# A change to a kernel

A Trainium2 kernel in Tile. Each change is traced through the code before it is run; then its result is given, and at the end why.

## The inputs

From the reference program:

~~~python
D_MODEL = 1024
BATCH = 1
SEQ = 256
DEPTH = 1
CHUNK = 64
P_DIM = 256
SB_HEAD_DIM = 64
SB_WIDTH = 3 * D_MODEL // 8
SB_HEADS = SB_WIDTH // SB_HEAD_DIM
SB_QBLOCK = 128
ML_HEADS = 4
ML_WIDTH = 3 * D_MODEL // 8
ML_HEAD_DIM = ML_WIDTH // ML_HEADS
CONV_K = 4
SGU_WIDTH = D_MODEL - SB_WIDTH - ML_WIDTH
SGU_GROUPS = 4
SGU_GROUP_DIM = SGU_WIDTH // SGU_GROUPS
SGU_BLOCK = 128
IN_SPLITS = (SB_WIDTH, SB_WIDTH, SB_WIDTH, ML_WIDTH, ML_WIDTH, ML_WIDTH, ML_WIDTH, ML_HEADS, ML_HEADS, SGU_WIDTH, SGU_WIDTH)
N_IN = 3 * SB_WIDTH + 4 * ML_WIDTH + 2 * ML_HEADS + 2 * SGU_WIDTH
N_GROUPS = 4
EXPERTS_PER_GROUP = 8
N_EXPERTS = N_GROUPS * EXPERTS_PER_GROUP
TOP_K = 2
D_EXPERT = D_MODEL // 4
MOE_BLOCK = 512
EPS = 1e-6
F32 = jnp.float32
CONV_WIDTH = D_MODEL
CONV_TAPS = 31
DIFF_HEADS = 8
DIFF_HEAD_DIM = 64
DIFF_V_DIM = 2 * DIFF_HEAD_DIM
QK_WIDTH = DIFF_HEADS * 2 * DIFF_HEAD_DIM
ATTN_WIDTH = DIFF_HEADS * DIFF_V_DIM
ROPE_THETA = 500000.0
Q_BLOCK = 128
TOP_K_2 = 8
def setup_inputs(seed=0):
    out = dict(first_inputs(seed))
    for name, value in second_inputs(seed + 1).items():
        if name != "x":
            out[name + "_2"] = value
    return out
def setup_inputs(seed=0):
    import zlib
    import numpy as np
    out = dict(_drawn_inputs(seed))
    spreads = {}
    factors = {'conv_b': 3.664,
     'igate_b': 46.644,
     'sgu_ln_b': 3.869,
     'router_gb': 3.415,
     'router_eb': 2.961,
     'ple_norm_g': 2.904,
     'norm1_g_2': 2.667,
     'conv_dw_b_2': 4.176,
     'conv_ln_g_2': 3.118,
     'conv_ln_b_2': 7.364,
     'b_pw2_2': 5.397,
     'q_norm_g_2': 4.268,
     'k_norm_g_2': 5.502,
     'lambda_q1_2': 124.96,
     'lambda_k1_2': 124.312,
     'lambda_q2_2': 7.469,
     'lambda_k2_2': 4.346,
     'subln_g_2': 2.757}
    for name, (base, spread) in spreads.items():
        noise = np.random.default_rng([zlib.crc32(name.encode()), seed]).standard_normal(out[name].shape)
        drawn = base * np.exp(spread * noise) if base else spread * noise
        out[name] = __import__('jax').numpy.asarray(drawn.astype(out[name].dtype))
    for name, factor in factors.items():
        out[name] = (out[name] * factor).astype(out[name].dtype)
    return out
~~~

## The kernel

This version passes the check below. Parts that the changes do not touch are left out, as marked.

~~~python
from contextlib import ExitStack
import concourse.bass as bass
import concourse.tile as tile
from concourse import mybir
from concourse._compat import with_exitstack
F32 = mybir.dt.float32
F32R = mybir.dt.float32r
BF16 = mybir.dt.bfloat16
I32 = mybir.dt.int32
AF = mybir.ActivationFunctionType
OP = mybir.AluOpType
AX = mybir.AxisListType
# ... lines 13 to 25 left out
D = 1024
EPS = 1e-6
BIG = 1e30
NOT_IN = 512.0
PAD = -1e38
RING = 6
EXTRA = (2, 3, 3)
# ... lines 33 to 38 stand in the diff
MAGIC = 12582912.0
INV_FREQ = [500000.0 ** (-2.0 * j / 16) for j in range(8)]
SHAPES = {
    "p64": [(0, 0, 64, 0), (1, 64, 64, 0)],
    "q32": [(i, 32 * i, 32, 0) for i in range(4)],
# ... lines 44 to 50 left out
def plan(nfix, kinds, ranks):
# ... lines 52 to 54 left out
    for kind in kinds:
# ... lines 56 to 59 left out
        elif kind == "M":
            groups += [(q, "d211")]
            place += [next(ranks["D"])] + [next(ranks["E"]) for _ in range(2)]
        elif kind == "B":
            groups += [(q, "s128")]
            place += [next(ranks["B"])]
        elif kind == "C":
            groups += [(q, "m96")]
            place += [next(ranks["C"]), next(ranks["E"])]
        elif kind == "D":
            groups += [(q, "p64")]
            place += [next(ranks["D"]) for _ in range(2)]
        else:
            groups += [(q, "q32")]
            place += [next(ranks["E"]) for _ in range(4)]
# ... lines 75 to 78 left out
GROUPS1, PLACE1 = plan(NFIX[32], "EDEEEEE", {"D": range(2), "E": range(2, 26)})
GROUPS2, PLACE2 = plan(NFIX[64], "MMDMMCDMAMDCMCDMCDBMCCCE",
                       {"A": [0], "B": [1], "C": range(2, 10), "D": range(10, 29), "E": range(29, 58)})
def tables():
    import numpy as np
    p = np.arange(128)
    cols, where = [], {}
    def put(name, a):
        a = np.asarray(a, np.float32)
        a = np.broadcast_to(a, (128, a.shape[-1])) if a.ndim == 1 else a
        where[name] = (sum(c.shape[1] for c in cols), a.shape[1])
        cols.append(a)
    for sh, segs in SHAPES.items():
# ... lines 92 to 95 left out
        put("t" + sh, t)
        put("m" + sh, m)
    for E, groups, place in ((32, GROUPS1, PLACE1), (64, GROUPS2, PLACE2)):
        e = np.arange(E)
        fixed = e < NFIX[E]
        put(f"place{E}", np.array(place))
        put(f"kmul{E}", np.where(fixed, 0, 64))
        put(f"kadd{E}", np.where(fixed, -1 - e, 63 - e))
        pe = np.minimum(p, E - 1)
        put(f"kmulc{E}", np.where(fixed, 0, 64)[pe][:, None])
        put(f"kaddc{E}", np.where(fixed, -1 - e, 63 - e)[pe][:, None])
        put(f"ecol{E}", pe[:, None])
# ... lines 108 to 113 left out
        put(f"cap{E}", cap)
        put(f"mem{E}", mem)
    return np.ascontiguousarray(np.concatenate(cols, axis=1)), where
MIXED2 = [(nm, j) for names, js in (("qkv", (0,)), ("qkv", (1,)), (("ga",), (0, 1)), ("qkv", (2,)), ("qkv", (3,)),
                                    (("gc",), range(4)), (("ga",), (2, 3))) for j in js for nm in names]
class Stream:
    def __init__(self, nc, pool, n):
        self.nc, self.rings = nc, [(pool, n, [], 1 << 30)]
        self.todo, self.idx = [], {}
        self.tiles, self.issued, self.limit = {}, 0, 1 << 30
        self.freed = set()
    def add(self, key, src, shape):
        self.idx[key] = len(self.todo)
        self.todo.append((key, src, shape))
    def extra(self, pool, n, last):
        self.rings.append((pool, n, [], self.idx[last]))
        self.pump()
    def pump(self):
        while self.issued < min(len(self.todo), self.limit):
# ... lines 133 to 137 left out
            key, src, shape = self.todo[self.issued]
# ... lines 139 to 146 left out
            used.append(self.issued)
            self.issued += 1
    def get(self, key):
        assert self.idx[key] < self.issued, key
        return self.tiles[key]
    def free(self, *keys):
        for k in keys:
            self.tiles.pop(k)
            self.freed.add(self.idx[k])
        self.pump()
# ... lines 157 to 159 left out
def two_blocks(ctx, tc, I, out):
    nc = tc.nc
    V, S, P, PE = nc.vector, nc.scalar, nc.gpsimd, nc.tensor
    def l0(name):
        a = I[name]
        return a[0]
    ring_p = ctx.enter_context(tc.tile_pool(name="ring", bufs=RING, reuse_waits="tile"))
    cst = ctx.enter_context(tc.tile_pool(name="cst", bufs=1, reuse_waits="tile"))
    res = ctx.enter_context(tc.tile_pool(name="res", bufs=1, reuse_waits="tile"))
    sm = ctx.enter_context(tc.tile_pool(name="sm", bufs=3, reuse_waits="tile"))
    gd = ctx.enter_context(tc.tile_pool(name="gd", bufs=1, space=bass.MemoryType.DRAM, reuse_waits="tile"))
    ps_w = ctx.enter_context(tc.tile_pool(name="ps_w", bufs=4, space=PSUM, reuse_waits="tile"))
    ctx.enter_context(tc.manual_schedule())
    def wk(shape, name="wk", dt=F32):
        return ps_w.tile(shape, dt, name=name, tag="wk")
# ... lines 175 to 180 left out
    def fk(shape, name="fk"):
        return banks["f"].tile(shape, F32, name=name, tag="fk")
    def ak(shape, name="ak"):
        return banks["a"].tile(shape, F32, name=name, tag="ak")
    st = Stream(nc, ring_p, RING)
# ... lines 186 to 194 stand in the diff
        st.add(("sq", j), cols(w_in, 256 * j, 256), (8, 256))
    st.add(("va", 0), cols(w_in, 768, 256), (8, 256))
# ... lines 197 to 212 stand in the diff
    def expert(w, q, eng=mybir.EngineType.SP):
        if q < NFIX[w.shape[0]]:
            return w[q]
        e = nc.values_load(order[w.shape[0]][0:1, q:q + 1], engines=[eng], min_val=0, max_val=w.shape[0] - 1)
        return w[bass.ds(e, 1)].rearrange("a r c -> (a r) c")
# ... lines 218 to 224 left out
    def down_of(name, q, k, f, last):
        if not last:
            return st.get((name, q))[:, k, 512 * f:512 * f + 512]
        return st.get((name, q - q % 4 + 2 * f + q % 4 // 2))[:, 2 * (q % 2) + k]
    keys1 = []
    for q0, sh in GROUPS1:
        if len(keys1) == len(GROUPS1) - 1:
            st.add(("pp", 0), l0("ple_proj_w").rearrange("(k p) c -> p k c", p=128), (2, 1024))
        qs = range(q0, q0 + SHAPES[sh][-1][0] + 1)
        keys1.append([[(n, q) for n in "gu" for q in qs], [("d", q) for q in qs]])
# ... lines 235 to 239 left out
    st.limit = st.idx[("g", NFIX[32])]
    for j in range(4):
        st.add(("pg", j), cols(l0("ple_gate_w"), 256 * j, 256), (8, 256))
    add_ada(3)
    w_in2 = l0("w_in_2")
    for j in range(4):
        st.add(("cb", j), cols(w_in2, 1024 + 256 * j, 256), (8, 256))
        st.add(("ca", j), cols(w_in2, 256 * j, 256), (8, 256))
    for nm, j in MIXED2:
        c0 = {"q": 2048, "k": 3072, "v": 4096, "gc": 5120, "ga": 6144}[nm]
        st.add((nm, j), cols(w_in2, c0 + 256 * j, 256), (8, 256))
    for m in (4, 5):
        add_ada(m)
    for nm, w in (("pw", "w_pw2_2"), ("wo2", "w_out_2")):
        for j in range(4):
            st.add((nm, j), l0(w).rearrange("(k p) c -> p k c", p=128)[:, :, 256 * j:256 * j + 256], (8, 256))
    w_gu, w_dn = l0("w_exp_gu_2"), l0("w_exp_down_2")
    w_sh = {"gu": l0("w_sh_gu_2"), "dn": l0("w_sh_down_2")}
# ... lines 258 to 266 left out
    for q0, sh, *again in GROUPS2:
        qs = range(q0 + len(again), q0 + SHAPES[sh][-1][0] + 1)
        keys2.append([[("gu", q, j) for j in range(2) for q in qs], [("dn", q) for q in qs]])
# ... lines 270 to 274 left out
    for i, g in enumerate(GROUPS2[:-1]):
        if len(GROUPS2[i + 1]) > 2:
            (gu, dn), (gu1, dn1) = keys2[i], keys2[i + 1]
            n, n1 = len(gu) // 2, len(gu1) // 2
            keys2[i], keys2[i + 1] = [[], []], [gu[:n] + gu1[:n1] + gu[n:] + gu1[n1:], dn + dn1]
# ... lines 280 to 285 stand in the diff
    def load(name, shape, src):
        t = cst.tile(shape, F32, name=name)
        P.dma_start(out=t, in_=src)
        return t
    def kcol(name):
        return l0(name).rearrange("(p k) -> p k", k=8)
# ... lines 292 to 294 left out
    t1 = ph.enter_context(tc.tile_pool(name="t1", bufs=2, reuse_waits="tile"))
    split = {}
    split["pool"] = ph.enter_context(tc.tile_pool(name="split1", bufs=AHEAD + 1, reuse_waits="tile"))
    mid_st, early = ph.enter_context(ExitStack()), ph.enter_context(ExitStack())
# ... lines 299 to 304 stand in the diff
    ident = cst.tile([128, 128], F32, name="ident")
    V.tensor_scalar(ident, jp, 0.0, None, op0=OP.is_equal)
    gn1 = load("gn1", [128, 8], kcol("norm1_g"))
# ... lines 308 to 314 stand in the diff
        P.tensor_scalar(t[:, :n], ms, scale, EPS, op0=OP.mult, op1=OP.add)
        P.tensor_tensor(dst, t[:, :n], halfneg[:, :n], op=OP.pow)
    def mean_sq(pool, ms, x, n):
        j = pool.tile([128, D], BF16, name="junk", tag="junk")
        S.activation(j[:, :n], x[:, 0], AF.Square, scale=float(n) ** -0.5, accum_out=ms[:, 0:1])
        j2 = pool.tile([128, D], BF16, name="junk2", tag="junk2")
# ... lines 321 to 331 left out
    def normed(pool, x, name, sq=None, tag="xp", junk=None, r=None):
        if r is None:
            r = inv_rms(pool, x, sq, junk)
        xp = pool.tile([128, 2, 8, 128], F32, name=name, tag=tag, bufs=1)
        for k in (0, 4):
            for tt in range(2):
                src = x[:, tt].rearrange("t (p k) -> t k p", k=8)[:, k:k + 4]
                if tt == 0:
                    V.tensor_scalar(xp[:, tt, k:k + 4], src, r[:, 0:1], None, op0=OP.mult)
                else:
                    S.activation(xp[:, tt, k:k + 4], src, AF.Copy, scale=r[:, 1:2])
        return xp
    def inv_rms(pool, x, sq=None, junk=None):
        ms = sm.tile([128, 2], F32, name="ms")
        if sq is None:
            mean_sq(junk or pool, ms, x, D)
# ... lines 348 to 350 left out
        rsqrt_small(r, ms, 1.0 if sq is None else 1.0 / D, 2)
        return r
    def turned(xp, ks=range(8)):
        for k in ks:
            ps = wk([128, T], "tr")
            for tt in range(2):
                PE.transpose(ps[:, 128 * tt:128 * tt + 128], xp[:, tt, k, :], ident)
            yield k, ps
    def to_T(xp, dst, g, b=None):
        for k, ps in turned(xp):
# ... lines 361 to 372 left out
    def to_parts(xp, x, g=None, ks=range(8)):
        for k, ps in turned(xp, ks):
            if g is None:
                S.activation(x[0][:, k], ps, AF.Copy)
                V.tensor_tensor(x[1][:, k], ps, x[0][:, k].bitcast(F32), op=OP.subtract)
            else:
                S.activation(x[0][:, k], ps, AF.Copy, scale=g[:, k:k + 1])
                V.scalar_tensor_tensor(x[1][:, k], ps, g[:, k:k + 1], x[0][:, k].bitcast(F32),
                                       op0=OP.mult, op1=OP.subtract)
    todo = []
    def fill(n=1):
        for _ in range(min(n, len(todo))):
            for prep, _ in todo[:AHEAD + 1]:
                prep()
            todo.pop(0)[1]()
            tick()
    def ready(n, eng):
        split["eng"] = eng
        for prep, _ in todo[:n]:
# ... lines 392 to 394 left out
    def defer(n, fn):
        later.append([n, fn])
# ... lines 397 to 402 left out
    def settle():
        while later:
            later.pop(0)[1]()
    def piece(prep, run):
        state = []
        def once():
            if not state:
                state.append(prep())
        todo.append((once, lambda: run(state[0])))
    def parts(w, free=None):
# ... lines 413 to 416 left out
        split.get("eng", V).tensor_tensor(lo, w, hi.bitcast(F32), op=OP.subtract)
        if free:
            st.free(free)
        return hi, lo
    def dense(key, evac, mms, bank=fk):
        ps = []
        def run(w, i):
            if i == 0:
                ps.append(bank([128, 2, 256]))
            mms(ps[0], w, i)
            if i == 1:
                evac(ps[0])
        return [(lambda i=i: parts(st.get(key)[:, 4 * i:4 * i + 4], key if i == 1 else None), lambda w, i=i: run(w, i))
                for i in range(2)]
    def queue(*pieces):
        for p in pieces:
            piece(*p)
    def crossed(a, b, *rest):
        return [a[0], b[0], a[1], b[1]] + [p for r in rest for p in r]
    def dense_tok(x, key, n, evac, bank=fk):
        def mms(ps, w, i):
            for tt in range(2):
                for k in range(4):
                    xs = [x[j][:, 4 * i + k, 128 * tt:128 * tt + 128] for j in range(2)]
                    for m, (a, b) in enumerate(((0, 0), (1, 0), (0, 1))):
                        PE.matmul(ps[:, tt, :n], lhsT=xs[a], rhs=w[b][:, k], skip_group_check=True,
                                  start=(i + tt + k + m == 0), stop=(i == 1 and k == 3 and m == 2))
        return dense(key, lambda ps: evac(ps[:, :, :n]), mms, bank)
    def dense_feat(x, key, m, nb, evac):
        def mms(ps, w, i):
            for b in range(nb):
                for k in range(4):
                    for z, (a, c) in enumerate(((0, 0), (0, 1), (1, 0))):
                        PE.matmul(ps[:m, b], lhsT=w[a][:, k, m * b:m * b + m], rhs=x[c][:, 4 * i + k],
# ... lines 451 to 459 stand in the diff
    wsl = e1.tile([128, 4, 128], F32, name="wsl")
    P.dma_start(out=wsl, in_=l0("sgu_w").rearrange("g t s -> t g s"))
    bsl = e1.tile([4, 128], F32, name="bsl")
    P.dma_start(out=bsl, in_=l0("sgu_b"))
    ifb = a1.tile([8, 1], F32, name="ifb")
    P.dma_start(out=ifb[0:4], in_=l0("igate_b").rearrange("(p k) -> p k", k=1))
    P.dma_start(out=ifb[4:8], in_=l0("fgate_b").rearrange("(p k) -> p k", k=1))
    where = tables()[1]
    tab = [cst.tile(list(I["tables"].shape), F32, name="tab")]
    P.dma_start(out=tab[0], in_=I["tables"])
    def iotas(pool):
        tab[1:] = [pool.tile([128, T], F32, name="iot"), pool.tile([128, 64], F32, name="iot0")]
        P.iota(tab[1], pattern=[[1, T]], base=0, channel_multiplier=0, allow_small_or_imprecise_dtypes=True)
        P.iota(tab[2], pattern=[[1, 64]], base=-int(NOT_IN), channel_multiplier=0, allow_small_or_imprecise_dtypes=True)
# ... lines 474 to 480 left out
    gcat = cst.tile([128, 8], F32, name="gcat")
    for k, n, nm in ((0, 3, "sb_out_g"), (3, 2, "sgu_out_g"), (5, 3, "mnorm_g")):
        P.dma_start(out=gcat[:, k:k + n], in_=l0(nm).rearrange("(k p) -> p k", p=128))
    P.tensor_scalar(gcat[:, 5:8], gcat[:, 5:8], 0.5, None, op0=OP.mult)
    gn2 = load("gn2", [128, 8], kcol("norm2_g"))
    gple = load("gple", [128, 8], kcol("ple_norm_g"))
    gn1b = load("gn1b", [128, 8], kcol("norm1_g_2"))
    gn2b = load("gn2b", [128, 8], kcol("norm2_g_2"))
    bada = load("bada", [128, 6, 8], l0("b_ada_2").rearrange("(m p k) -> p m k", p=128, k=8))
    rw1 = cst.tile([128, 8, 64], F32, name="rw1", tag="rw")
    P.memset(rw1, 0.0)
    P.dma_start(out=rw1[:, :, 0:4], in_=l0("router_gw").rearrange("(p k) c -> p k c", k=8))
    P.dma_start(out=rw1[:, :, 12:44], in_=l0("router_ew").rearrange("(p k) c -> p k c", k=8))
    rb1 = cst.tile([128, 44], F32, name="rb1")
    P.memset(rb1[:, 4:12], PAD)
    P.dma_start(out=rb1[:, 0:4], in_=bcast_rows(l0("router_gb")))
    P.dma_start(out=rb1[:, 12:44], in_=bcast_rows(l0("router_eb")))
# ... lines 498 to 504 left out
    guv = e1.tile([128, 2, 2, 256], F32, name="guv")
    cin = e1.tile([96, 8, 3 + T], F32, name="cin")
# ... lines 507 to 517 left out
    def put_va(ps):
        S.activation(vaT, ps[:, 0], AF.Copy)
        defer(1, turn_va)
# ... lines 521 to 525 left out
    def put_vo(j, ps):
# ... lines 527 to 529 left out
        elif j == 1:
# ... lines 531 to 535 left out
    def gates(w):
        ps = wk([8, T], "if")
        for k in range(8):
            for m, (a, b) in enumerate(((0, 0), (0, 1), (1, 0))):
                PE.matmul(ps, lhsT=w[a][:, k], rhs=xs[b][:, k], start=(k + m == 0), stop=(k == 7 and m == 2))
        V.tensor_scalar(zrow, ps, ifb, None, op0=OP.add)
        defer(1, turn_gates)
    def turn_gates():
        ps = wk([128, 2, 8], "if")
# ... lines 545 to 551 left out
        V.tensor_tensor(lo, wif, hi.bitcast(F32), op=OP.subtract)
        return hi, lo
    def put_cv(j, ps):
        S.activation(cin[:, 2 * j:2 * j + 2, 3:], ps, AF.Copy)
        for i in (2 * j, 2 * j + 1):
            V.tensor_scalar(cacc[:, i], cin[:, i, 3:], cvT[:, i, 3:4], cvT[:, i, 4:5], op0=OP.mult, op1=OP.add)
        for tap in range(3):
            for i in (2 * j, 2 * j + 1):
                V.scalar_tensor_tensor(cacc[:, i], cin[:, i, tap:tap + T], cvT[:, i, tap:tap + 1],
# ... lines 561 to 566 stand in the diff
        queue(*dense_feat(xs, ("sq", j), 128, 2, lambda ps, j=j: put_sq(j, ps)))
    queue(*dense_tok(xs, ("va", 0), 256, lambda ps: V.tensor_copy(va[:, :, 0:256], ps)))
    queue(*dense_feat(xs, ("va", 1), 128, 1, put_va))
# ... lines 570 to 581 stand in the diff
    V.tensor_scalar(negge, jp, 0.0, -BIG, op0=OP.is_le, op1=OP.mult)
    neggt = cst.tile([128, 128], BF16, name="neggt")
    V.tensor_scalar(neggt, jp, 0.0, -BIG, op0=OP.is_lt, op1=OP.mult)
    neglt = cst.tile([128, 128], BF16, name="neglt")
    V.tensor_scalar(neglt, jp, 0.0, -BIG, op0=OP.is_gt, op1=OP.mult)
    mlt = cst.tile([128, 128], F32, name="mlt")
    V.tensor_scalar(mlt, jp, 0.0, None, op0=OP.is_gt)
    onesb = cst.tile([128, 128], BF16, name="onesb")
    V.memset(onesb, 1.0)
    zerob = cst.tile([128, 128], BF16, name="zerob")
    V.memset(zerob, 0.0)
    rank_in = cst.tile([128, T], BF16, name="rank_in")
    V.memset(rank_in[:, 128:T], 1.0)
    V.scalar_tensor_tensor(rank_in[:, 0:128], ident, -NOT_IN, mlt, op0=OP.mult, op1=OP.add)
    twice = cst.tile([128, 64], F32, name="twice")
    V.tensor_tensor(twice, ident[:, 0:64], ident[:, 64:128], op=OP.add)
    nge = cst.tile([128, 128], F32, name="nge")
    V.tensor_scalar(nge, jp, 0.0, -1.0, op0=OP.is_le, op1=OP.mult)
    nle = cst.tile([128, 128], F32, name="nle")
    V.tensor_scalar(nle, jp, 0.0, -1.0, op0=OP.is_ge, op1=OP.mult)
    nones = cst.tile([128, 128], F32, name="nones")
    V.memset(nones, -1.0)
    fill(8)
    wsT = e1.tile([128, 4, 128], F32, name="wsT")
    ps = wk([128, 4, 128], "ws")
# ... lines 607 to 610 left out
    ps = wk([128, 4], "bs")
    PE.transpose(ps, bsl, ident[0:4, 0:4])
    bsT = e1.tile([128, 4], F32, name="bsT")
    V.tensor_copy(bsT, ps)
    fill(2)
    yp = a1.tile([128, 2, 8, 128], F32, name="yp", tag="xp")
# ... lines 617 to 621 left out
    def sgu_a():
        mu = e1.tile([128, 8], F32, name="mu")
        V.tensor_reduce(mu, vg, axis=AX.X, op=OP.add)
        V.tensor_scalar(mu, mu, -1.0 / 64, None, op0=OP.mult)
        V.tensor_tensor(vg, vg, mu[:, :, None].to_broadcast([128, 8, 64]), op=OP.add)
        vsq = e1.tile([128, 8, 64], F32, name="vsq", tag="junk2")
        S.activation(vsq, vg, AF.Square)
        vv = a1.tile([128, 8], F32, name="vv")
        V.tensor_reduce(vv, vsq, axis=AX.X, op=OP.add)
        vr = e1.tile([128, 8], F32, name="vr")
        rsqrt_small(vr, vv, 1.0 / 64, 8)
        sg["vr"] = vr
    def sgu_b():
        V.tensor_tensor(vg, vg, sg["vr"][:, :, None].to_broadcast([128, 8, 64]), op=OP.mult)
        P.tensor_tensor(vt, vt, sgul[:, 0:1].to_broadcast([128, 2, 256]), op=OP.mult)
        P.tensor_tensor(vt, vt, sgul[:, 1:2].to_broadcast([128, 2, 256]), op=OP.add)
    def sgu_c():
# ... lines 639 to 641 left out
        yc = e1.tile([128, 4, 2, 64], F32, name="yc", tag="wsl")
        V.tensor_tensor(yc, px, bsT[:, :, None, None].to_broadcast([128, 4, 2, 64]), op=OP.add)
        yct = e1.tile([128, 2, 4, 64], F32, name="yct")
# ... lines 645 to 647 left out
        mean_sq(e1, ms, yct.rearrange("p t g c -> p t (g c)"), 256)
# ... lines 649 to 658 left out
        S.activation(lt, lt, AF.Exp, scale=-1.0)
        S.activation(lt, lt, AF.Ln, bias=1.0)
        V.scalar_tensor_tensor(lf, zf, 0.0, lt, op0=OP.min, op1=OP.subtract)
# ... lines 662 to 685 left out
        V.tensor_tensor(nm, nFs, negM, op=OP.add)
# ... lines 687 to 697 left out
    pya = [ak([128, 384], "pya") for _ in range(2)]
    sb = {}
    def sb_a(hd):
# ... lines 701 to 708 left out
        S.activation(e, e, AF.Exp, scale=-1.0)
        S.activation(e, e, AF.Ln, bias=1.0)
        sp = t1.tile([128, 3, 128], F32, name="sb_sp", bufs=3)
        V.scalar_tensor_tensor(sp, z, 0.0, e, op0=OP.max, op1=OP.add)
        V.tensor_tensor(sp[:, 0::2], sp[:, 0::2], mlt[:, None, :].to_broadcast([128, 2, 128]), op=OP.mult)
# ... lines 714 to 716 left out
        PE.matmul(z, lhsT=nge, rhs=sp, start=False, stop=False, skip_group_check=True)
# ... lines 718 to 722 left out
        sb[hd] = a
    def sb_c(hd):
        a = sb.pop(hd)
        v0, v1 = va[:, 0, 64 * hd:64 * hd + 64], va[:, 1, 64 * hd:64 * hd + 64]
        PE.matmul(pya[0][:, 64 * hd:64 * hd + 64], lhsT=a[:, 0], rhs=v0, start=True, stop=True)
# ... lines 728 to 770 stand in the diff
        pw = wk([128, 3, 128], "pw")
        sel = ident[0:4, hd:hd + 1].to_broadcast([4, 128])
        PE.matmul(pw[:, 0:2], lhsT=sel, rhs=gt["negM"], start=True, stop=False, skip_group_check=True)
        PE.matmul(pw[:, 2], lhsT=sel, rhs=gt["negM"][:, 128:256], start=False, stop=False, skip_group_check=True)
        PE.matmul(pw[:, 0], lhsT=identb, rhs=neggt, start=False, stop=False, skip_group_check=True)
        PE.matmul(pw[:, 2], lhsT=identb, rhs=neggt, start=False, stop=True, skip_group_check=True)
# ... lines 777 to 781 left out
        S.activation(wd[:, 0:2], pw[:, 0:2], AF.Exp, bias=gt["gcol"][:, 0, hd:hd + 1])
        S.activation(wd[:, 2], pw[:, 2], AF.Exp, bias=gt["gcol"][:, 1, hd:hd + 1])
# ... lines 784 to 786 left out
    def ml_b(hd):
        sw = mm.pop(hd)
        if not pn:
            pn.extend(ak([128, 4, 97], "pn") for _ in range(2))
# ... lines 791 to 794 left out
    wo = [dense_tok(ys, ("wo", j), 256, lambda ps, j=j: put_wo(j, ps), bank=fk if j < 2 else ak) for j in range(4)]
# ... lines 796 to 799 left out
    def put_ya():
        ms = sm.tile([128, 2], F32, name="ms")
        j1 = m1.tile([128, D], BF16, name="junk", tag="junk")
        for tt in range(2):
            S.activation(j1[:, :384], pya[tt], AF.Square, scale=384.0 ** -0.5, accum_out=ms[:, tt:tt + 1])
        r = sm.tile([128, 2], F32, name="rstd")
        rsqrt_small(r, ms, 1.0, 2)
# ... lines 807 to 813 stand in the diff
                fill()
        S.preload_act_table_set("natural_log_exp_and_others")
    def next_ring(old, name, n, stack, last):
        old.close()
        pool = tc.tile_pool(name=name, bufs=n, side="right", reuse_waits="tile")
        st.extra(stack.enter_context(pool), n, last)
    fill(2)
    sgu_a()
    fill(1)
    silu()
# ... lines 824 to 830 stand in the diff
            sb_a(i)
        if i == 6:
            S.preload_act_table_set("exp_and_others")
            S.activation(osig, osig, AF.Tanh, scale=0.5)
        if 6 <= i:
            ml_a(i - 6)
        fill()
        if 0 <= i - 8:
# ... lines 839 to 845 stand in the diff
        if i in also:
            also[i]()
        if i == 7:
            put_ya()
            next_ring(mid_st, "ring1c", EXTRA[2], last_ring, ("d", 25))
        if i == 8:
            queue(*[w[0] for w in wo])
    ml_b(2)
    ml_b(3)
    to_parts(yp, ys, gcat, range(5))
    hb = [t1.tile([128, 4, 96], F32, name="hb", tag="sb_e") for _ in range(2)]
    hsq = [t1.tile([128, 4, 96], F32, name="hsq", tag="sb_sp", bufs=3) for _ in range(2)]
# ... lines 858 to 863 left out
    for tt in range(2):
        V.tensor_tensor(hb[tt], pn[tt][:, :, 0:96], den[:, tt, :, None].to_broadcast([128, 4, 96]), op=OP.mult)
        S.activation(hsq[tt], hb[tt], AF.Square)
    fill(len(todo) - 2)
# ... lines 868 to 871 left out
    for tt in range(2):
        V.tensor_tensor(hb[tt], hb[tt], hr[:, tt, :, None].to_broadcast([128, 4, 96]), op=OP.mult)
        V.scalar_tensor_tensor(mixed(tt, 5, 3), osig[:, tt], 1.0, hb[tt].rearrange("t g c -> t (g c)"),
                               op0=OP.add, op1=OP.mult)
    fill(2)
    ada2 = ada(2, wk)
    queue(*ada2[:2])
    to_parts(yp, ys, gcat, range(5, 8))
    queue(*[w[1] for w in wo])
    queue(*ada2[2:])
    fill(len(todo) - 2)
    next_ring(ph, "ring1d", 1, last_ring, ("d", 25))
    dp.close()
    def tok_parts(xp, hi, lo):
        P.tensor_copy(hi[:, 1], xp[:, 1])
        P.tensor_tensor(lo[:, 1], xp[:, 1], hi[:, 1].bitcast(F32), op=OP.subtract)
        S.activation(hi[:, 0], xp[:, 0], AF.Copy)
        V.tensor_tensor(lo[:, 0], xp[:, 0], hi[:, 0].bitcast(F32), op=OP.subtract)
    def start_y(y):
        for tt in range(2):
            for f in range(2):
                PE.matmul(y[tt][f], lhsT=zerob, rhs=onesb[:, None, :].to_broadcast([128, 4, 128]), start=True, stop=False,
                          skip_group_check=True)
    def router(pool, xT, w):
        ps = wk([128, T], "rt")
# ... lines 897 to 922 left out
        ps = wk([128, 2, 64], "pos")
# ... lines 924 to 931 left out
    def sorted_experts(k, tp, E, ng, pos_e, posT_e, selb, W_e, limit):
# ... lines 933 to 963 left out
        st.limit = limit
# ... lines 965 to 983 left out
        pw = wk([128, 512], "wq")
        for tt in range(2):
            PE.transpose(pw[0:E, 128 * tt:128 * tt + 128], W_e[:, tt], ident)
        WT = tp.tile([E, T], F32, name="WT", tag="hh", bufs=1)
        V.tensor_copy(WT, pw[0:E, 0:256])
        yield r
        pw = wk([128, 512], "wq")
        for tt in range(2):
            PE.matmul(pw[:, E * tt:E * tt + E], lhsT=WT[:, 128 * tt:128 * tt + 128], rhs=perm, start=True, stop=True)
        W = k.tile([128, 2, E], F32, name="Wq")
        V.tensor_copy(W, pw[:, 0:2 * E].rearrange("p (a b) -> p a b", a=2))
        r.update(pos=pos, posT=posT, cnt=cnt, flag=flag, W=W)
        yield r
    def moe(E, k_pool, tp, groups, xhi, xlo, pos_e, posT_e, selb, W_e, gc, bc, y, gate_of, up_of, gu_of, down_of, keys,
# ... lines 998 to 1013 left out
        def dispatch(s):
            d = tp.tile([128, 2, 256], F32R, name="disp")
            for j in range(2):
                for qi, off, w, base in SG[2 * s + j]:
                    q = groups[2 * s + j][0] + qi
                    V.tensor_tensor(d[:, :, 128 * j + off:128 * j + off + w],
                                    (iot if s else tab[2])[:, None, base:base + w].to_broadcast([128, 2, w]),
                                    (so["pos"] if s else pos_e)[:, :, q:q + 1].to_broadcast([128, 2, w]), op=OP.is_equal)
# ... lines 1022 to 1034 left out
        def dispT(g):
# ... lines 1036 to 1039 left out
            for qi, off, w, base in SG[g]:
                PE.matmul(ps[off:off + w, 0:256], lhsT=identb[:E, q0 + qi:q0 + qi + 1].to_broadcast([E, w]),
# ... lines 1042 to 1053 left out
        def gate_up(g, between=lambda: None):
# ... lines 1055 to 1057 left out
            if gu_of:
                for k in range(8):
# ... lines 1060 to 1063 left out
                    if k == 3:
                        st.free(*keys(g)[0][:len(keys(g)[0]) // 2])
            else:
                for part, of in ((0, gate_of), (1, up_of)):
# ... lines 1068 to 1073 left out
                    if part == 0:
                        st.free(*keys(g)[0][:len(keys(g)[0]) // 2])
            GU[g] = ps
        def act(g):
            ps = GU.pop(g)
            sg = tp.tile([128, 256], F32, name="sg", bufs=1)
            S.activation(sg, ps[:, 0:256], AF.Silu)
# ... lines 1081 to 1085 left out
        def trans(g):
            hh = GU.pop(g)
# ... lines 1088 to 1119 left out
        def spill(e, base, room):
# ... lines 1121 to 1125 left out
            V.scalar_tensor_tensor(d, so["pos"][:, :, e:e + 1].to_broadcast([128, 2, 64]), -float(base),
                                   iot[:, None, 0:64].to_broadcast([128, 2, 64]), op0=OP.add, op1=OP.is_equal)
# ... lines 1128 to 1132 left out
            PE.matmul(pd[:, 0:256], lhsT=identb[:E, e:e + 1].to_broadcast([E, 128]), rhs=so["posT"], start=True, stop=True)
# ... lines 1134 to 1136 left out
            V.tensor_tensor(xg, ps, gc[:, :, None].to_broadcast([128, 8, 64]), op=OP.mult)
            if bc is not None:
                V.tensor_tensor(xg, xg, bc[:, :, None].to_broadcast([128, 8, 64]), op=OP.add)
# ... lines 1140 to 1148 left out
            S.activation(sg[64:128], pu[0:64, 0:256], AF.Silu)
# ... lines 1150 to 1198 left out
        for g in range(NG):
# ... lines 1200 to 1209 left out
            st.free(*keys(g)[0][len(keys(g)[0]) // 2:])
# ... lines 1211 to 1222 left out
            st.free(*keys(g)[1])
# ... lines 1224 to 1238 left out
        P.dma_start(out=t, in_=src)
        return t
    def load_pre():
        pre["rw2"] = cst.tile([128, 8, 64], F32, name="rw2", tag="rw")
        P.dma_start(out=pre["rw2"], in_=l0("w_router_2").rearrange("(p k) c -> p k c", k=8))
        stage = pr.tile([128, D], F32, name="stage", tag="finalg")
        pre["pin"] = stage[:, 0:512].rearrange("t (a c) -> t a c", a=2)
        P.dma_start(out=pre["pin"], in_=I["p"][0, 0].rearrange("(a t) c -> t a c", a=2))
        crow = pr.tile([34, D], F32, name="crow", tag="pT")
        P.dma_start(out=crow[0:31], in_=l0("conv_dw_2"))
# ... lines 1249 to 1253 left out
        for i, nm in enumerate(("q_norm_g_2", "k_norm_g_2")):
            P.dma_start(out=pre["qkg"][:, i], in_=bcast_rows(l0(nm)[0:16]))
            for m in range(2):
                P.dma_start(out=pre["gturn"][64 * m:64 * m + 64, i:i + 1], in_=l0(nm).rearrange("(p k) -> p k", k=1))
        pre["sub"] = prload("sub", [128, 128], bcast_rows(l0("subln_g_2")))
        pre["lam4"] = stage[:, 512:768].rearrange("t (a c) -> t a c", a=4)
        for i, nm in enumerate(("lambda_q1_2", "lambda_k1_2", "lambda_q2_2", "lambda_k2_2")):
            P.dma_start(out=pre["lam4"][:, i], in_=bcast_rows(l0(nm)))
        pre["posi"] = pr.tile([128, 2], I32, name="posi")
        P.dma_start(out=pre["posi"], in_=l0("positions_2").rearrange("(a t) -> t a", a=2))
    def pre_a():
        dwT = pr.tile([128, 8, 34], F32, name="dwT")
        ps = wk([128, 8, 34], "dw")
# ... lines 1267 to 1270 left out
        ps = wk([128, 2, T], "tr")
# ... lines 1272 to 1288 left out
    def pre_b():
# ... lines 1290 to 1307 left out
        for which in range(2):
            for i, (t, g) in enumerate(((1, 0), (0, 1), (1, 1), (0, 0))):
                V.tensor_tensor(rope[:, which, i], scs[:, t],
                                pre["qkg"][:, which, None, 8 * g:8 * g + 8].to_broadcast([128, 2, 8]), op=OP.mult)
# ... lines 1312 to 1314 left out
        pre["finalg"] = pr.tile([128, D], F32, name="finalg", tag="finalg")
        P.dma_start(out=pre["finalg"], in_=bcast_rows(I["final_g"]))
# ... lines 1317 to 1323 left out
    tp = ph.enter_context(tc.tile_pool(name="moe1_t", bufs=2, reuse_waits="tile"))
# ... lines 1325 to 1332 left out
    xp = normed(tp, h, "xp2", hsum, "xg0")
# ... lines 1334 to 1336 left out
    to_T(xp, xT2, gn2)
    tok_parts(xp, xhi, xlo)
    ps = router(tp, xT2, rw1)
    fill(1)
    lg = b1.tile([128, 2, 44], F32, name="lg")
    V.tensor_tensor(lg, ps[:, :, :44], rb1[:, None, :].to_broadcast([128, 2, 44]), op=OP.add)
# ... lines 1343 to 1345 left out
    V.tensor_tensor(ge, lg[:, :, 0:4], gm[:, :, 0:1].to_broadcast([128, 2, 4]), op=OP.subtract)
    S.activation(ge, ge, AF.Exp)
    for tt in range(2):
        V.tensor_tensor(ev[:, tt, 0:32].rearrange("p (g e) -> p g e", g=4),
                        lg[:, tt, 12:44].rearrange("p (g e) -> p g e", g=4),
                        gpen[:, tt, :, None].to_broadcast([128, 4, 8]), op=OP.add)
# ... lines 1352 to 1355 left out
    V.tensor_tensor(W1, ev[:, :, 0:32], em[:, :, 0:1].to_broadcast([128, 2, 32]), op=OP.subtract)
    S.activation(W1, W1, AF.Exp)
    def weights1():
        fill(1)
        put_posT()
        V.tensor_tensor(W1, W1, selb, op=OP.mult)
# ... lines 1362 to 1365 left out
        V.tensor_tensor(W1, W1, gw[:, :, 0:1].to_broadcast([128, 2, 32]), op=OP.mult)
# ... lines 1367 to 1370 left out
    def open_proj():
        last_ring.close()
        pp = pp_st.enter_context(tc.tile_pool(name="pp", bufs=1, side="right", reuse_waits="tile"))
        pps.append(pp.tile([128, 2, D], F32, name="pps"))
    def proj(*js):
        pss = {}
        for j in js:
            ps = pss[j] = wk([128, 2, 256], "pp")
            for tt in range(2):
                for k in range(2):
                    PE.matmul(ps[:, tt], lhsT=pre["pT"][:, k, 128 * tt:128 * tt + 128],
                              rhs=st.get(("pp", 0))[:, k, 256 * j:256 * j + 256], start=(k == 0), stop=(k == 1))
        def put():
            for j, ps in pss.items():
                S.activation(pps[0][:, :, 256 * j:256 * j + 256], ps, AF.Copy)
        return put
# ... lines 1387 to 1390 left out
        P.dma_start(out=w, in_=expert(w_down, q, mybir.EngineType.Pool)
                    .rearrange("(p k) c -> p k c", k=2)[:, k, 512 * f:512 * f + 512])
# ... lines 1393 to 1398 left out
    moe(32, k1, tp, GROUPS1, xhi, xlo, pos, posT, selb, W1, gn2, None, y,
        lambda e, k: st.get(("g", e))[:, k], lambda e, k: st.get(("u", e))[:, k], None,
# ... lines 1401 to 1404 left out
    st.free(("pp", 0))
# ... lines 1406 to 1408 left out
    b2 = ple.enter_context(tc.tile_pool(name="b2", bufs=1, reuse_waits="tile"))
    t2 = ple.enter_context(tc.tile_pool(name="t2", bufs=2, reuse_waits="tile"))
    xs = halves(b2, "x3")
    sums = b2.tile([128, 2, 2, 4], F32, name="sums")
    def put_pg(j, ps):
# ... lines 1414 to 1420 left out
        (V if j == 3 else P).tensor_tensor(h[:, :, c], sg, pre["finalg"][:, None, c].to_broadcast([128, 2, 256]), op=OP.mult)
# ... lines 1422 to 1432 left out
        else:
            defer(1, squares)
    queue(*crossed(*(dense_tok(xs, ("pg", j), 256, lambda ps, j=j: put_pg(j, ps)) for j in range(4))))
    queue(*ada(3, fk))
    taps = {V: [], P: []}
    def conv_some(eng, n):
        q = taps[eng]
        for _ in range(n):
            if not q:
                return
            i, tap = q[0].pop(0)
# ... lines 1444 to 1454 left out
        for _ in range(n):
# ... lines 1456 to 1477 left out
    xp = normed(b2, h, "xp3", r=r)
# ... lines 1479 to 1484 left out
    V.tensor_reduce(ssum, sums, axis=AX.X, op=OP.add)
# ... lines 1486 to 1496 left out
    a2 = ph.enter_context(tc.tile_pool(name="a2", bufs=1, reuse_waits="tile"))
    t2 = ph.enter_context(tc.tile_pool(name="t2b", bufs=2, reuse_waits="tile"))
    dwT, rope, gturn, sub, nlam = (pre[n] for n in ("dwT", "rope", "gturn", "sub", "nlam"))
    xs = halves(a2, "x4")
    x4.extend(xs)
    acc = a2.tile([128, 8, T], F32, name="acc")
    xp = normed(a2, h, "xp4", r=r4)
    fill(2)
    for k, ps in turned(xp):
# ... lines 1506 to 1517 left out
    P.dma_start(out=bpw, in_=bcast_rows(l0("b_pw2_2")))
# ... lines 1519 to 1527 left out
        S.activation(sq, pv, AF.Square, scale=0.125)
        ss = sm.tile([128, 8], F32, name="ss8")
        V.tensor_reduce(ss, sq, axis=AX.X, op=OP.add)
        P.tensor_scalar(ss, ss, EPS, None, op0=OP.add)
        rr = sm.tile([128, 8], F32, name="rr8")
        P.tensor_tensor(rr, ss, half8, op=OP.pow)
# ... lines 1534 to 1571 left out
    at = {}
# ... lines 1573 to 1582 left out
        at[hd] = psc
# ... lines 1584 to 1590 left out
        at[hd] = psc, mx
# ... lines 1592 to 1600 left out
        at[hd] = ex, sm2
# ... lines 1602 to 1605 left out
        tiles = ((0, slice(0, 1)), (1, slice(1, 3)))
# ... lines 1607 to 1611 left out
        at[hd] = ex
# ... lines 1613 to 1616 left out
        at[hd] = paT
# ... lines 1618 to 1621 left out
        at[hd] = aT
# ... lines 1623 to 1650 left out
        P.tensor_tensor(s, x(0), x(1), op=OP.add)
# ... lines 1652 to 1691 left out
        for ks in (range(4), range(4, 8)):
# ... lines 1693 to 1719 left out
    after = {}
# ... lines 1721 to 1730 left out
        step(1, 0, 0, P if n in WHEN["pool"] else V)
# ... lines 1732 to 1737 left out
    P.dma_start(out=ln["g1b"], in_=gb[2].to_broadcast([128, D]))
# ... lines 1739 to 1747 left out
    st.extra(ph.enter_context(tc.tile_pool(name="ring2", bufs=EXTRA2, reuse_waits="tile")), EXTRA2, ("dn", 63))
    k2 = ph.enter_context(tc.tile_pool(name="k2", bufs=1, reuse_waits="tile"))
    tp = ph.enter_context(tc.tile_pool(name="moe2_t", bufs=2, reuse_waits="tile"))
# ... lines 1751 to 1764 left out
    xp = normed(tp, h, "xp5", hsum, "xg0")
# ... lines 1766 to 1770 left out
    ps = router(tp, xT, pre["rw2"])
# ... lines 1772 to 1804 left out
    gr, _ = top_of(gv, gt8, 8, 4)
# ... lines 1806 to 1810 left out
    er, _ = top_of(ev, et, 64, 8)
# ... lines 1812 to 1817 left out
        V.tensor_tensor(W2, selb, sc, op=OP.mult)
        V.tensor_reduce(wsum[:, :, 0], W2, axis=AX.X, op=OP.add)
        V.reciprocal(wsum, wsum)
        V.tensor_scalar(wsum, wsum, 2.5, None, op0=OP.mult)
        V.tensor_tensor(W2, W2, wsum.to_broadcast([128, 2, 64]), op=OP.mult)
# ... lines 1823 to 1825 left out
        P.dma_start(out=w.rearrange("p a b -> p (a b)"),
                    in_=expert(w_gu, q, mybir.EngineType.Pool).rearrange("(p k) c -> p k c", k=8)[:, k])
    def again_down2(w, q, k, f):
        P.dma_start(out=w, in_=expert(w_dn, q, mybir.EngineType.Pool).rearrange("(p k) c -> p k c", k=2)[:, k, 512 * f:512 * f + 512])
# ... lines 1830 to 1846 left out
def kernel(**inputs):
# ... lines 1848 to 1860 left out
    for i, (shape, dtype) in enumerate(_OUTS):
        dt = _mybir.dt.from_np(_np.dtype(dtype))
        outs.append(nc.dram_tensor(f"out_{i}_dram", shape, dt, kind="ExternalOutput").ap())
# ... lines 1864 to 1868 left out
~~~

## The check

Each version is built for the chip and then run in the instruction-level simulator with its race detector on. The run must end, and the outputs must be finite and agree with the reference within bounds. A version can fail by a data race, a semaphore race, a deadlock, NaN or inf, wrong values, a read of memory that it has not written, or a refusal by the build. The simulator fills memory that was never written with NaN and refuses most reads of bytes that still belong to an earlier tile. Tile gives a tile its slot at its first write; tiles of one tag take their slots in the order in which the code first writes them, while other ready work may be reordered; a deadlock over slots is found when the kernel is built.

## Change 1, to the kernel above

~~~diff
--- before.py
+++ after.py
@@ -33,6 +33,7 @@
 EXTRA2 = 10
 AHEAD = 2
 ON_POOL = (0, 3, 6)
+WARM = 20
 TWO_PI = 6.283185307179586
 TWO_PI_PARTS = (6.28125, 0.0019340515136718750, 1.2556659146e-06)
 PI_IN = 3.1415925
@@ -186,9 +187,14 @@
     ring_st, last_ring, pp_st = (ctx.enter_context(ExitStack()) for _ in range(3))
     def cols(w, c0, n, k=8):
         return w.rearrange("(p k) c -> p k c", k=k)[:, :, c0:c0 + n]
-    w_in = l0("w_in")
+    w_in, w_ada = l0("w_in"), l0("w_ada_2")
+    def add_ada(m, ks=range(4)):
+        for i in ks:
+            st.add(("ad", m, i), cols(w_ada, D * m, D)[:, 2 * i:2 * i + 2], (2, D))
+    add_ada(1, (0, 1))
     for j in range(4):
         st.add(("cv", j), cols(w_in, 1152 + 192 * j, 192), (8, 192))
+        add_ada(1, {0: (2,), 1: (3,)}.get(j, ()))
     for j in range(2):
         st.add(("uv", j), cols(w_in, 2696 + 256 * j, 256), (8, 256))
     for j in range(3):
@@ -197,16 +203,11 @@
     st.add(("va", 1), cols(w_in, 1024, 128), (8, 128))
     for j in range(3):
         st.add(("vo", j), cols(w_in, 1920 + 256 * j, 256), (8, 256))
-    w_ada = l0("w_ada_2")
-    def add_ada(m):
-        for i in range(4):
-            st.add(("ad", m, i), cols(w_ada, D * m, D)[:, 2 * i:2 * i + 2], (2, D))
     add_ada(0)
     w_out = l0("w_out").rearrange("(k p) c -> p k c", p=128)
     for j in range(4):
         c = slice(256 * j, 256 * j + 256)
         st.add(("wo", j), [(0, 3, w_out[:, 0:3, c]), (3, 2, w_out[:, 6:8, c]), (5, 3, w_out[:, 3:6, c])], (8, 256))
-    add_ada(1)
     add_ada(2)
     w_gate, w_up, w_down = l0("w_gate"), l0("w_up"), l0("w_down")
     order = {}
@@ -280,6 +281,8 @@
     limit2 = st.idx[("gu", NFIX[64], 0)]
     h = res.tile([128, 2, D], F32, name="h")
     hsum = res.tile([128, 2, 4], F32, name="hsum")
+    cact = cst.tile([128, 8], F32, name="c_in")
+    nc.sync.dma_start(out=cact, in_=l0("c_2").rearrange("(p k) -> p k", k=8))
     for tt in range(2):
         nc.sync.dma_start(out=h[:, tt], in_=l0("x")[128 * tt:128 * tt + 128, :])
     st.extra(ring_st.enter_context(tc.tile_pool(name="ring1", bufs=EXTRA[0], side="right", reuse_waits="tile")), EXTRA[0], ("ad", 3, 3))
@@ -299,6 +302,8 @@
     m1 = mid_st.enter_context(tc.tile_pool(name="m1", bufs=1, reuse_waits="tile"))
     e1 = early.enter_context(tc.tile_pool(name="e1", bufs=1, reuse_waits="tile"))
     jp = cst.tile([128, 256], I32, name="jp", tag="mrow0")[:, 0:128]
+    warm = e1.tile([128, 512], BF16, name="warm")
+    V.memset(warm, 0.0)
     P.iota(jp, pattern=[[1, 128]], base=0, channel_multiplier=-1)
     halfneg = cst.tile([128, 8], F32, name="halfneg")
     P.memset(halfneg, -0.5)
@@ -308,7 +313,6 @@
     lrows = e1.tile([5, 768], F32, name="lrows")
     P.dma_start(out=lrows[0:4], in_=l0("conv_w"))
     P.dma_start(out=lrows[4:5], in_=I["conv_b"])
-    cact = load("c_in", [128, 8], kcol("c_2"))
     wif = load("wif", [128, 8, 8], cols(w_in, 2688, 8))
     def rsqrt_small(dst, ms, scale, n):
         t = sm.tile([128, 8], F32, name="rs_t")
@@ -451,9 +455,54 @@
                                   skip_group_check=True, start=(i + b + k + z == 0),
                                   stop=(i == 1 and k == 3 and z == 2))
         return dense(key, lambda ps: evac(ps[:m, :nb]), mms)
+    mod = cst.tile([128, 6, 8], F32, name="mod")
+    a1c = cst.tile([128, 8], F32, name="a1c")
+    a2c = cst.tile([128, 8], F32, name="a2c")
+    gb = {}
+    def ada(m, bank):
+        ps = []
+        def run(i):
+            if i == 0:
+                ps.append(bank([128, 512], "ad"))
+            for n in range(2):
+                k = 2 * i + n
+                for j in range(4):
+                    PE.matmul(ps[0][32 * j:32 * j + 32, :256], lhsT=cact[:, k:k + 1].to_broadcast([128, 32]),
+                              rhs=st.get(("ad", m, i))[:, n, 256 * j:256 * j + 256], start=(k == 0), stop=(k == 7))
+            st.free(("ad", m, i))
+            if i < 3:
+                return
+            defer(0, put)
+        def put():
+            row = cst.tile([128, 256], F32, name=f"mrow{m}", tag=f"mrow{m % 2}")
+            V.tensor_copy(row, ps[0][:, :256])
+            P.dma_start(out=mod[:, m], in_=row[0:128:32].rearrange("a (p k) -> a p k", k=8))
+            defer(5, finish)
+        def finish():
+            P.tensor_tensor(mod[:, m], mod[:, m], bada[:, m], op=OP.add)
+            if m == 1:
+                P.tensor_scalar(a1c, mod[:, 1], 1.0, None, op0=OP.add)
+                P.tensor_tensor(a1c, a1c, gn1b, op=OP.mult)
+            elif m == 4:
+                P.tensor_scalar(a2c, mod[:, 4], 1.0, None, op0=OP.add)
+                P.tensor_tensor(a2c, a2c, gn2b, op=OP.mult)
+            elif m in (2, 5):
+                if m == 2:
+                    P.tensor_scalar(mod[:, m], mod[:, m], 0.5, None, op0=OP.mult)
+                gb[m] = gd.tile([1, D], F32, name=f"gd{m}")
+                P.dma_start(out=gb[m].rearrange("a (p k) -> (a p) k", k=8), in_=mod[:, m])
+        return [(lambda: None, lambda _, i=i: run(i)) for i in range(4)]
     xs = halves(a1, "x1")
+    pw = ak([128, 512], "warm")
+    for _ in range(WARM):
+        PE.matmul(pw, lhsT=warm[:, 0:128], rhs=warm, start=True, stop=True)
+    S.activation(cact, cact, AF.Silu)
+    ada1 = ada(1, ak)
+    ada1[0][1](None)
     xp = normed(a1, h, "xp1", junk=e1)
-    to_parts(xp, xs, gn1)
+    to_parts(xp, xs, gn1, range(4))
+    ada1[1][1](None)
+    to_parts(xp, xs, gn1, range(4, 8))
     sgul = e1.tile([128, 2, 256], F32, name="sgul")
     P.dma_start(out=sgul[:, 0], in_=bcast_rows(l0("sgu_ln_g")))
     P.dma_start(out=sgul[:, 1], in_=bcast_rows(l0("sgu_ln_b")))
@@ -561,6 +610,9 @@
                                        cacc[:, i], op0=OP.mult, op1=OP.add)
     for j in range(4):
         queue(*dense_feat(xs, ("cv", j), 96, 2, lambda ps, j=j: put_cv(j, ps)))
+    for n, p in ((1, ada1[2]), (3, ada1[3])):
+        piece(*p)
+        todo.insert(n, todo.pop())
     for j in range(2):
         queue(*dense_tok(xs, ("uv", j), 256, lambda ps, j=j: S.activation(guv[:, j], ps, AF.Gelu_apprx_tanh)))
     for j in range(3):
@@ -570,12 +622,12 @@
     piece(gate_parts, gates)
     for j in range(3):
         queue(*dense_tok(xs, ("vo", j), 256, lambda ps, j=j: put_vo(j, ps)))
-    fill(1)
+    fill(2)
     ps = wk([128, 8, 5], "cw")
     for j in range(8):
         PE.transpose(ps[:96, j, :], lrows[0:5, 96 * j:96 * j + 96], ident[0:5, 0:5])
     V.tensor_copy(cvT, ps[:96])
-    fill(1)
+    fill(2)
     identb = cst.tile([128, 128], BF16, name="identb")
     V.tensor_copy(identb, ident)
     negge = cst.tile([128, 128], BF16, name="negge")
@@ -728,43 +780,6 @@
         PE.matmul(pya[1][:, 64 * hd:64 * hd + 64], lhsT=a[:, 1], rhs=v0, start=True, stop=False)
         PE.matmul(pya[1][:, 64 * hd:64 * hd + 64], lhsT=a[:, 2], rhs=v1, start=False, stop=True)
     rb2 = load("rb2", [128, 64], bcast_rows(l0("router_bias_2")))
-    mod = cst.tile([128, 6, 8], F32, name="mod")
-    a1c = cst.tile([128, 8], F32, name="a1c")
-    a2c = cst.tile([128, 8], F32, name="a2c")
-    gb = {}
-    def ada(m, bank):
-        ps = []
-        def run(i):
-            if i == 0:
-                ps.append(bank([128, 512], "ad"))
-            for n in range(2):
-                k = 2 * i + n
-                for j in range(4):
-                    PE.matmul(ps[0][32 * j:32 * j + 32, :256], lhsT=cact[:, k:k + 1].to_broadcast([128, 32]),
-                              rhs=st.get(("ad", m, i))[:, n, 256 * j:256 * j + 256], start=(k == 0), stop=(k == 7))
-            st.free(("ad", m, i))
-            if i < 3:
-                return
-            defer(0, put)
-        def put():
-            row = cst.tile([128, 256], F32, name=f"mrow{m}", tag=f"mrow{m % 2}")
-            V.tensor_copy(row, ps[0][:, :256])
-            P.dma_start(out=mod[:, m], in_=row[0:128:32].rearrange("a (p k) -> a p k", k=8))
-            defer(5, finish)
-        def finish():
-            P.tensor_tensor(mod[:, m], mod[:, m], bada[:, m], op=OP.add)
-            if m == 1:
-                P.tensor_scalar(a1c, mod[:, 1], 1.0, None, op0=OP.add)
-                P.tensor_tensor(a1c, a1c, gn1b, op=OP.mult)
-            elif m == 4:
-                P.tensor_scalar(a2c, mod[:, 4], 1.0, None, op0=OP.add)
-                P.tensor_tensor(a2c, a2c, gn2b, op=OP.mult)
-            elif m in (2, 5):
-                if m == 2:
-                    P.tensor_scalar(mod[:, m], mod[:, m], 0.5, None, op0=OP.mult)
-                gb[m] = gd.tile([1, D], F32, name=f"gd{m}")
-                P.dma_start(out=gb[m].rearrange("a (p k) -> (a p) k", k=8), in_=mod[:, m])
-        return [(lambda: None, lambda _, i=i: run(i)) for i in range(4)]
     qkb, pn = cacc, []
     mm = {}
     def ml_a(hd):
@@ -807,7 +822,6 @@
         for tt in range(2):
             V.tensor_scalar(mixed(tt, 0, 3), pya[tt], r[:, tt:tt + 1], None, op0=OP.mult)
     def silu():
-        S.activation(cact, cact, AF.Silu)
         for j in range(4):
             S.activation(qkb[:, 2 * j:2 * j + 2], cacc[:, 2 * j:2 * j + 2], AF.Silu)
             if j % 2:
@@ -824,7 +838,6 @@
     sgu_b()
     fill(1)
     queue(*ada(0, fk))
-    queue(*ada(1, wk))
     also = {0: sgu_c, 1: lambda: next_ring(early, "ring1b", EXTRA[1], ring_st, ("ad", 3, 3)), 3: gate_a, 4: gate_b, 5: gate_c}
     for i in range(10):
         if i < 6:
@@ -839,7 +852,7 @@
             ml_b(i - 8)
         if 0 <= i - 1 < 6:
             sb_b(i - 1)
-        if i < 9:
+        if i < 5:
             fill()
         if 0 <= i - 2 < 6:
             sb_c(i - 2)
~~~

### Trace

**Step 1. The diff in order.**
- `WARM = 20` is a new constant.
- Stream order: `("ad",1,0)` and `("ad",1,1)` come first, `("ad",1,2)` follows cv0 and `("ad",1,3)` follows cv1. The `add_ada(1)` after `wo` goes.
- `cact` (cst, 8 floats per partition) is loaded on sync before `x`; the gpsimd load goes.
- `warm`, bf16 [128, 512], lies in `e1` and is zeroed by Vector.
- `mod`, `a1c`, `a2c`, `gb` and `ada` move ahead of `xs`.
- Two `ak` PSUM tiles are new: `pw` and the accumulator of `ada(1)`. The Silu of `cact` moves up, and `to_parts` is split in two.
- Two ada pieces are inserted into `todo`. Two `fill(1)` become `fill(2)`.
- `queue(*ada(1, wk))` goes, and the loop's second fill runs for `i < 5` instead of `i < 9`.

**Step 2. Does the stream have each tile when it is asked for?** The main ring has 6 slots and ring1 has `EXTRA[0]` = 2. The first eight entries are ad10, ad11, cv0, ad12, cv1, ad13, cv2, cv3. Uses begin with ad10 and ad11, direct calls before any fill, and each ends in `st.free(("ad", m, i))`. All eight fit in the eight slots, so `assert self.idx[key] < self.issued` holds for ad12 and ad13 too. The slot choice in `pump` is left out. An ad tile is (2, 1024), as many elements as (8, 256).

**Step 3. Queue positions.** After the four cv items, `todo` is [cv0a, cv0b, cv1a, cv1b, ...]. `insert(1)` gives [cv0a, ad2, cv0b, cv1a, ...]. `insert(3)` gives [cv0a, ad2, cv0b, ad3, cv1a, ...]. The first fill preps `todo[:3]` = cv0a, ad2, cv0b; ad2's prep returns None, and cv0b's prep frees cv0. Entry ad13 is used before cv1, out of stream order. Both are issued, so the swap asks for no tile that is missing. An ada piece takes no hi/lo pair, so the split pool's `AHEAD + 1` = 3 buffers see no more demand than before.

**Step 4. Is `cvT` written before `put_cv` reads it?** `put_cv(0)` runs at cv0b. The first `fill(2)` runs cv0a and ad2. Then come the eight transposes of `lrows` and `V.tensor_copy(cvT, ps[:96])`. The second `fill(2)` runs cv0b and ad3. The read follows the write; a first fill of three would have broken it. The printed counts close this.

**Step 5. `cact`.** Its writer is now `nc.sync.dma_start(out=cact, ...)`, then `S.activation(cact, cact, AF.Silu)`. The first reader is ada1[0], called two lines below. The old Silu in `silu()` is removed, so it is applied once. ada(0), ada(2) and later calls read the same tile. The source view `"(p k) -> p k", k=8` equals `kcol`. The cross-engine edges come from tile tracking.

**Step 6. Names used by `finish`.** It reads `bada` and `gn1b`, which are loaded after the new `ada` definition. ada1[3] runs as the fourth piece and `put` is deferred by 0. `finish` is deferred by five ticks and so lands inside `fill(8)`. Both loads precede the first fill in the text, and the closure resolves the names when called. `mod` and `a1c` exist by then. `a1c` is written after `mod[:, 1]` has its bias added, in order on gpsimd and on tracked tiles.

**Step 7. Row tags.** `jp` holds tag `mrow0` and is read until `nle`. Would the early ada row overwrite it? The tag is `f"mrow{m % 2}"`, so m = 1 takes `mrow1`. ada(0), which takes `mrow0`, is still queued after `sgu_b()`, past every printed use of `jp`. This closes.

**Step 8. PSUM tiles under `ak`.** First writes run in this order: warm, ad(1), pya0, pya1, pn0, pn1, then wo2 and wo3. The number of buffers is left out. Taking two, pya0 reuses warm's bank and pya1 reuses that of ad(1). The first pya write is `sb_c(0)` at i = 2, long after `V.tensor_copy(row, ps[0][:, :256])` is traced in the early fills. Two tiles were added, so the later order keeps its parity. No slot waits on a reader that is issued later.

**Step 9. Matmul flags.** The 20 warm matmuls each write 512 fp32, one bank, with `start=True, stop=True`, from bf16 operands zeroed by memset. Nobody reads the result. The ada accumulator spans many other matmuls in time. Its four column blocks at 32j are four quadrants, each with one group and `start=(k == 0)`. The PSUM page of the Trainium skill says that the flag clears the bits of one bank on the written quadrants only. Other groups lie in other banks while it is open, so the partial sums of ada1[0] survive until k = 7.

**Step 10. Loop balance.** Four ada(1) pieces leave the late queue, and the second fill loses i = 5, 6, 7 and 8, also four. Through the first fill of i = 5, the same 11 fills take place as before. Printed pieces before ada(0): 8+4+6+2+2+1+6 = 29. Printed old fills before the loop: 1+1+8+2+2+1+2+1 = 18, which leaves 11. The last vo piece thus runs at i = 5's first fill, as before, ahead of `ml_a(0)` at i = 6. Hidden fills would shift both versions alike.

**Step 11. ada(0) is now later.** Its pieces run at i = 6, 7, 8 and 9 in an `fk` bank. Then `fill(len(todo) - 2)` with four wo first halves runs wo0 and wo1, both in `fk`. If there are two buffers, wo0 takes the other one and wo1 takes that of ada(0). `put` is deferred by 0 and thus runs by the tick after wo0 at the latest, so the copy out precedes wo1. No cycle follows. The body of `tick` is left out. `mod[:, 0]` is consumed only much later.

**Step 12. Closing of `e1`.** `next_ring(early, ...)` runs at i = 1. `warm` was last read before `normed`. Its release hangs on those matmuls alone.

**Step 13. Space.** `e1` grows by 1024 bytes per partition. The cst tiles only move. The total cannot be formed from the printed lines.

**Step 14. Later stream order.** It is now vo, ad0 ×4, wo ×4, ad2. Uses are ad0, then the wo first halves, then ada2[:2]. That holds four wo tiles plus two ad tiles, no more than the six-slot main ring, with the extra ring besides.

**Step 15. Weighing.** No fault was reached. The riskiest new access is the accumulator of ada(1), held in an `ak` bank that pya later takes; it is closed by `V.tensor_copy(row, ps[0][:, :256])`, traced before the first `sb_c`. What remains is the unseen space total and the unseen body of `pump`. The forecast is a pass.

Verdict before the run: it passes the check (chance of passing: 86 in 100).

### Result

The version passed the check. It also gave the right result on a Trainium2 chip.

## Why change 1 passed

A near version deadlocked:

~~~text
DeadlockException: Deadlock detected!
Tile mrow0_393 (needed by I-394, InstTensorCopy from kernel.py::478) is waiting for a slot of tag 'mrow0' (without tag= or offset=, a tile's tag is its name) of pool 'cst' (bufs=1); all of that tag's slots are held by jp_120.
Tile whi_518 (needed by I-520, InstActivation from kernel.py::420) is waiting for a slot of tag 'whi' (without tag= or offset=, a tile's tag is its name) of pool 'split1' (bufs=3); all of that tag's slots are held by whi_421, whi_450, whi_489.
[cut]
~~~

From that version to this one:

~~~diff
--- before.py
+++ after.py
@@ -192,8 +192,8 @@
         for i in ks:
             st.add(("ad", m, i), cols(w_ada, D * m, D)[:, 2 * i:2 * i + 2], (2, D))
-    add_ada(0, (0, 1))
+    add_ada(1, (0, 1))
     for j in range(4):
         st.add(("cv", j), cols(w_in, 1152 + 192 * j, 192), (8, 192))
-        add_ada(0, {0: (2,), 1: (3,)}.get(j, ()))
+        add_ada(1, {0: (2,), 1: (3,)}.get(j, ()))
     for j in range(2):
         st.add(("uv", j), cols(w_in, 2696 + 256 * j, 256), (8, 256))
@@ -204,9 +204,9 @@
     for j in range(3):
         st.add(("vo", j), cols(w_in, 1920 + 256 * j, 256), (8, 256))
+    add_ada(0)
     w_out = l0("w_out").rearrange("(k p) c -> p k c", p=128)
     for j in range(4):
         c = slice(256 * j, 256 * j + 256)
         st.add(("wo", j), [(0, 3, w_out[:, 0:3, c]), (3, 2, w_out[:, 6:8, c]), (5, 3, w_out[:, 3:6, c])], (8, 256))
-    add_ada(1)
     add_ada(2)
     w_gate, w_up, w_down = l0("w_gate"), l0("w_up"), l0("w_down")
@@ -498,9 +498,9 @@
         PE.matmul(pw, lhsT=warm[:, 0:128], rhs=warm, start=True, stop=True)
     S.activation(cact, cact, AF.Silu)
-    ada0 = ada(0, ak)
-    ada0[0][1](None)
+    ada1 = ada(1, ak)
+    ada1[0][1](None)
     xp = normed(a1, h, "xp1", junk=e1)
     to_parts(xp, xs, gn1, range(4))
-    ada0[1][1](None)
+    ada1[1][1](None)
     to_parts(xp, xs, gn1, range(4, 8))
     sgul = e1.tile([128, 2, 256], F32, name="sgul")
@@ -611,5 +611,5 @@
     for j in range(4):
         queue(*dense_feat(xs, ("cv", j), 96, 2, lambda ps, j=j: put_cv(j, ps)))
-    for n, p in ((1, ada0[2]), (3, ada0[3])):
+    for n, p in ((1, ada1[2]), (3, ada1[3])):
         piece(*p)
         todo.insert(n, todo.pop())
@@ -838,7 +838,6 @@
     sgu_b()
     fill(1)
-    queue(*ada(1, fk))
+    queue(*ada(0, fk))
     also = {0: sgu_c, 1: lambda: next_ring(early, "ring1b", EXTRA[1], ring_st, ("ad", 3, 3)), 3: gate_a, 4: gate_b, 5: gate_c}
-    print('TODO',len(todo))
     for i in range(10):
         if i < 6:
@@ -854,5 +853,5 @@
         if 0 <= i - 1 < 6:
             sb_b(i - 1)
-        if i < 9:
+        if i < 5:
             fill()
         if 0 <= i - 2 < 6:
~~~

The early modulation row could most easily have broken the version. `put` first writes `row`, tagged `f"mrow{m % 2}"`, in `cst`, which has `bufs=1`. `jp` already occupies `tag="mrow0"`, and `V.tensor_scalar(negge, jp, ...)` through `V.tensor_scalar(nle, jp, ...)` read it after the second `fill(2)`.

The near version ran `ada(0, ak)` early, so `put` asked for `mrow0` while `jp` still had readers to come. The message names that pair: `mrow0_393`, needed by the InstTensorCopy I-394, waits on a slot held by `jp_120`. That copy is very likely `V.tensor_copy(row, ps[0][:, :256])`. It likely stands ahead of the remaining `jp` readers on the Vector queue, so `jp` cannot be released. The `whi_518` wait, with three `whi` tiles held, is likely a consequence.

Here `ada1 = ada(1, ak)` takes `mrow1`, which `jp` does not hold. `queue(*ada(0, fk))` leaves the first use of `mrow0` by a row until after `nle`. The slot rule comes from the message and the check's account of Tile, the tag from the code. The stream entries were swapped to match, so the early `st.get(("ad", 1, i))` finds its tile.

The trace in hindsight. The forecast was right, and Step 7 decided it: it asks about `mrow0`, finds `jp` in it until `nle`, and places m = 1 in `mrow1`.

Step 3 is false in "Entry ad13 is used before cv1". The prep loop runs first. The fill that runs cv0b preps cv1a, and the fill that runs ad3 preps cv1b, freeing cv1, before ad3's matmuls. Here cv0, ad12, cv1 and ad13 are used in stream order.

The counts 29, 18 and 11 in Step 10 hold. Steps 6 and 11 rest on the unseen `tick`, Steps 8 and 11 on unseen bank counts, and Step 2 on the unseen part of `pump`. The pass settles that the space, the bank reuse and the ring order work in this version.

To carry over. When a deferred computation with a computed tag such as `f"mrow{m % 2}"` is moved earlier under `manual_schedule`, work out which tag its index gives, and check that the single slot's present holder has no reader still to come on the queue of the new tile's first write, nor one on another queue that waits for work behind that write.
